# A change to a kernel

A Trainium2 kernel in Tile for eight cores. Each change is traced through the code before it is run; then its result is given, and at the end why.

## The inputs

From the reference program:

~~~python
D_MODEL = 1024
BATCH = 1
SEQ = 256
DEPTH = 2
MEM_LEN = 256
EPS = 1e-6
MIX_WIDTH = D_MODEL
GROUP_WIDTH = MIX_WIDTH // 4
GLA_HEADS = 4
GLA_DV = GROUP_WIDTH // GLA_HEADS
GLA_DK = GLA_DV // 2
GLA_RANK = 16
GLA_TAU = 16.0
GLA_CHUNK = 64
POOL_WINDOWS = (2, 4, 8, 16)
POOL_GROUPS = len(POOL_WINDOWS)
POOL_CG = GROUP_WIDTH // POOL_GROUPS
DSA_HEADS = 4
DSA_DH = GROUP_WIDTH // DSA_HEADS
IDX_HEADS = 8
IDX_DIM = 32
DSA_TOPK_MAX = 256
DSA_QBLOCK = 128
SGU_GROUPS = 4
SGU_CHUNK = 128
SGU_CG = GROUP_WIDTH // SGU_GROUPS
REL_BUCKETS = 32
REL_MAX_DIST = 128
XA_HEADS = 4
XA_DH = 64
D_FF = 2816
N_EXPERTS = 8
TOP_K = 2
D_FF_EXPERT = 3584
IN_SPLITS = (
    GLA_HEADS * GLA_DK, GLA_HEADS * GLA_DK, GROUP_WIDTH, GROUP_WIDTH, GLA_RANK,
    GROUP_WIDTH,
    GROUP_WIDTH, GROUP_WIDTH, GROUP_WIDTH, IDX_HEADS * IDX_DIM, IDX_DIM, IDX_HEADS,
    2 * GROUP_WIDTH,
)
IN_WIDTH = sum(IN_SPLITS)
kernel_name = 'hybrid_parallel_group_block'
F32 = jnp.float32
~~~

The reference program's inputs, by name, type and shape, before any split over the cores:

~~~text
x: bfloat16 [1, 256, 1024]
mem: bfloat16 [1, 256, 1024]
rel_bias: bfloat16 [32, 4]
final_norm: bfloat16 [1024]
norm_mix: bfloat16 [2, 1024]
w_in: bfloat16 [2, 1024, 2616]
gla_wa2: bfloat16 [2, 16, 128]
gla_ba: bfloat16 [2, 128]
gla_norm: bfloat16 [2, 256]
pool_w: bfloat16 [2, 4, 64, 64]
pool_b: bfloat16 [2, 4, 64]
pool_scale: bfloat16 [2, 256]
sgu_ln_g: bfloat16 [2, 256]
sgu_ln_b: bfloat16 [2, 256]
sgu_w: bfloat16 [2, 4, 128, 128]
sgu_b: bfloat16 [2, 4, 128]
w_out: bfloat16 [2, 1024, 1024]
norm_xa: bfloat16 [2, 1024]
norm_mem: bfloat16 [2, 1024]
xa_wq: bfloat16 [2, 1024, 256]
xa_wkv: bfloat16 [2, 1024, 512]
xa_wo: bfloat16 [2, 256, 1024]
norm_ffn: bfloat16 [2, 1024]
ffn_w1: bfloat16 [1, 1024, 2816]
ffn_w3: bfloat16 [1, 1024, 2816]
ffn_w2: bfloat16 [1, 2816, 1024]
router: bfloat16 [1, 1024, 8]
moe_w1: bfloat16 [1, 8, 1024, 3584]
moe_w3: bfloat16 [1, 8, 1024, 3584]
moe_w2: bfloat16 [1, 8, 3584, 1024]
~~~

## The kernel

This version passes the check below. Parts that the changes do not touch are left out, as marked.

~~~python
import math
import numpy as np
import ml_dtypes
import concourse.bass as bass
from concourse import mybir
from concourse.kernels.custom_comms.mesh import (
    tile_mesh_allgather_device,
    tile_mesh_alltoall_device,
    tile_mesh_reducescatter_device,
)
G8 = [list(range(8))]
BF = mybir.dt.bfloat16
F16 = mybir.dt.float16
F32 = mybir.dt.float32
AF = mybir.ActivationFunctionType
OP = mybir.AluOpType
# ... lines 17 to 57 left out
def _pool_band():
    out = np.zeros((8, 128, 2, 128), np.float32)
    for pid in range(8):
        hf, g = pid // 4, pid % 4
        win = (2, 4, 8, 16)[g]
        for i in range(128):
            t = hf * 128 + i
            cnt = min(t + 1, win)
            for s in range(max(0, t - win + 1), t + 1):
# ... lines 67 to 69 left out
def kernel(tc, ins, outs):
# ... lines 71 to 74 left out
    anti = np.fliplr(ident).copy()
# ... lines 76 to 80 left out
    c_bf = nc.inline_tensor(cb.astype(bfn), name="c_bf")
# ... lines 82 to 84 left out
    c_f = nc.inline_tensor(np.concatenate([ident, smask, iota1], axis=1), name="c_f")
# ... lines 86 to 96 left out
    def mkpool(**kw):
        p = tc.tile_pool(**kw)
        pools.append(p)
        return p.__enter__()
    cp = mkpool(name="cp", bufs=1)
    wp = mkpool(name="wp", bufs=1)
    ap = mkpool(name="ap", bufs=1)
    pp = mkpool(name="pp", bufs=8, space=bass.MemoryType.PSUM)
    def ps(name="ps", dt=F32, cols=512, parts=128):
        return pp.tile([128, 512 if dt == F32 else 1024], dt, name=name, tag="b")
# ... lines 107 to 178 stand in the diff
    band = cp.tile([128, 2, 128], BF, name="band")
    nc.sync.dma_start(out=band[:], in_=c_band[bass.ds(pid_s, 1), :, :].rearrange("o p (a t) -> p (o a) t", a=2))
    oh = cp.tile([33, 512], BF, name="oh")
    nc.scalar.dma_start(out=oh[:], in_=c_oh[:, :])
    rb = cp.tile([33, 1], BF, name="rb")
    nc.vector.memset(rb[:], 1.0)
    nc.scalar.dma_start(out=rb[0:32, :], in_=ins["rel_bias"][:, :])
    wa2 = cp.tile([128, 2, 32], BF, name="wa2")
    nc.scalar.dma_start(out=wa2[32:48, :, :], in_=ins["gla_wa2"].rearrange("l r c -> r l c"))
    prm = cp.tile([128, 16], BF, name="prm")
    nc.vector.memset(prm[:], 0.0)
    colw = dict(ba=0, gnorm=2, pb=4, pscale=6)
    nc.scalar.dma_start(out=prm[0:32, 0:2], in_=ins["gla_ba"].rearrange("l c -> c l"))
    nc.scalar.dma_start(out=prm[0:64, 2:4], in_=ins["gla_norm"].rearrange("l c -> c l"))
    nc.scalar.dma_start(out=prm[64:128, 4:6], in_=ins["pool_b"].rearrange("l o c -> c (l o)"))
    nc.scalar.dma_start(out=prm[64:128, 6:8], in_=ins["pool_scale"].rearrange("l c -> c l"))
    prf = cp.tile([128, 16], F32, name="prf")
    nc.vector.tensor_copy(prf[:], prm[:])
    plw = cp.tile([64, 2, 64], BF, name="plw")
    nc.scalar.dma_start(out=plw[:], in_=ins["pool_w"].rearrange("l o c d -> c (l o) d"))
    lng = cp.tile([128, 2, 64], BF, name="lng")
    lnb = cp.tile([128, 2, 64], BF, name="lnb")
    nc.scalar.dma_start(out=lng[:], in_=ins["sgu_ln_g"].rearrange("l c -> (l c)").partition_broadcast(128).rearrange("p (l c) -> p l c", l=2))
    nc.scalar.dma_start(out=lnb[:], in_=ins["sgu_ln_b"].rearrange("l c -> (l c)").partition_broadcast(128).rearrange("p (l c) -> p l c", l=2))
    sgw = cp.tile([128, 2, 128], BF, name="sgw")
    nc.scalar.dma_start(out=sgw[:], in_=ins["sgu_w"].rearrange("l o t s -> t (l o) s"))
    sgb = cp.tile([1, 2, 128], BF, name="sgb")
    nc.scalar.dma_start(out=sgb[:], in_=ins["sgu_b"].rearrange("l o t -> o l t"))
    wkv = cp.tile([128, 2, 8, 64], BF, name="wkv")
    nc.scalar.dma_start(out=wkv[:], in_=ins["xa_wkv"].rearrange("l (k p) c -> p l k c", p=128))
    rtb = cp.tile([128, 8, 8], BF, name="rtb")
# ... lines 210 to 261 stand in the diff
        for l in range(2):
            nc.gpsimd.tensor_tensor(out=wg[:, l], in0=wkv[:, l], in1=bc(gains["norm_mem"][:, l, :].unsqueeze(2), [128, 8, 64]), op=OP.mult)
        for l in range(2):
            p = ps("kvk")
            for k in range(8):
                nc.tensor.matmul(p[0:64, 0:256], wg[:, l, k, :], mn_all[:, :, k, :], start=k == 0, stop=k == 7)
            nc.scalar.copy(kv_k[:, l, :], p[0:64, 0:256])
# ... lines 269 to 272 left out
            nc.scalar.copy(kv_v[:, l].rearrange("p a c -> p (a c)"), p[:, 0:128])
        kA = cp.tile([64, 8, 512], F16, name="kA")
        vA = cp.tile([128, 8, 256], F16, name="vA")
        tile_mesh_allgather_device(tc, kA[:], kv_k[:].rearrange("p l m -> p (l m)"), "R p f -> S p R f", replica_groups=G8)
        tile_mesh_allgather_device(tc, vA[:], kv_v[:].rearrange("p l a c -> p (l a c)"), "R p f -> S p R f", replica_groups=G8)
        return kA, vA
    Tb = cp.tile([128, 256], BF, name="Tb")
    def bias_prep():
        p = ps("bias")
        nc.tensor.matmul(p[0:1, 0:512], rb[0:33, :], oh[0:33, :], start=True, stop=True)
        bv = cp.tile([1, 512], BF, name="bv")
        nc.scalar.copy(bv[:], p[0:1, 0:512])
        nc.sync.dma_start(out=bias_dram[:].unsqueeze(0), in_=bv[:])
        nc.sync.dma_start(out=Tb[:, 0:128], in_=bass.AP(bias_dram, 128, [[1, 128], [1, 128]]))
        nc.sync.dma_start(out=Tb[:, 128:256], in_=bass.AP(bias_dram, (1 - hf_s) * 256, [[1, 128], [1, 128]]))
    sgT = cp.tile([128, 2, 128], BF, name="sgT")
    def sgu_prep():
        for l in range(2):
            p = ps("sgt", BF)
            nc.tensor.transpose(p[:, 0:128], sgw[:, l, :], I_b)
            nc.vector.tensor_tensor(out=sgT[:, l, :], in0=p[:, 0:128], in1=TRIU, op=OP.mult)
    m1 = ins["moe_w1"][0, 0].rearrange("(k p) f -> p k f", p=128)
    m3 = ins["moe_w3"][0, 0].rearrange("(k p) f -> p k f", p=128)
# ... lines 296 to 304 stand in the diff
            t = wp.tile([128, 8, 256], BF, name=f"mp{len(wtiles)}", tag=f"mp{len(wtiles)}")
            pace(nc.sync.dma_start(out=t[:], in_=src[:, :, 256 * i : 256 * i + 256]), after)
            wtiles.append(t[:])
    def prefetch_area(tag, n, after=None):
        big = wp.tile([128, n, 8, 256], BF, name="ma_" + tag, tag=tag)
        for j in range(n):
            src, i = pieces[len(wtiles)]
            pace(nc.sync.dma_start(out=big[:, j], in_=src[:, :, 256 * i : 256 * i + 256]), after)
            wtiles.append(big[:, j])
# ... lines 314 to 320 stand in the diff
            for k in range(8):
                if full:
                    nc.tensor.matmul(p[0:n, 0:256], win[:, k, c0 : c0 + n], hno[:, :, k, :], start=k == 0, stop=k == 7)
                else:
                    nc.tensor.matmul(p[0:n, 0:128], win[:, k, c0 : c0 + n], hh(k), start=k == 0, stop=k == 7)
            return p
        kiT = ap.tile([128, 256], F16, name="kiT")
        p = wst(128, 128, True)
        nc.scalar.copy(kiT[:], p[:, 0:256])
        qiT = ap.tile([128, 2, 128], F16, name="qiT")
        for j in range(2):
            p = wst(512 + 128 * j, 128, False)
# ... lines 333 to 341 stand in the diff
        dts = []
        for i in range(4):
            p = ps("dots")
            for j in range(2):
                nc.tensor.matmul(p[:, 256 * j : 256 * j + 256], qiT[32 * i : 32 * i + 32, j, :], kiT[32 * i : 32 * i + 32, :], start=True, stop=True)
# ... lines 347 to 353 stand in the diff
        z3 = ap.tile([128, 128], F16, name="z3")
        p = wst(256, 128, False)
        nc.scalar.copy(z3[:], p[:, 0:128])
        zt = ap.tile([128, 2, 192], F16, name="zt")
# ... lines 358 to 372 stand in the diff
        st = ap.tile([128, 6], F32, name="st")
        nc.vector.bn_stats(out=st[:], in_=gv[:])
        mv = ap.tile([128, 2], F32, name="mv")
        nc.vector.bn_aggr(out=mv[:], in_=st[:])
        rs = ap.tile([128, 1], F32, name="rs")
        act(rs[:], mv[:, 1:2], AF.Ln, bias=epsc[:])
        act(rs[:], rs[:], AF.Exp, scale=-0.5)
        vn = ap.tile([128, 64], F32, name="vn")
        nc.vector.tensor_scalar(out=vn[:], in0=gv[:, bass.ds(g_v * 64, 64)], scalar1=mv[:, 0:1], scalar2=rs[:], op0=OP.subtract, op1=OP.mult)
        nc.gpsimd.tensor_tensor(out=vn[:], in0=vn[:], in1=lng[:, l, :], op=OP.mult)
        vnb = ap.tile([128, 64], F16, name="vnb")
        nc.gpsimd.tensor_tensor(out=vnb[:], in0=vn[:], in1=lnb[:, l, :], op=OP.add)
        oo = ap.tile([128, 2, 4, 2, 32], F16, name="oo")
        def dst(rows, m, c=0):
            return oo[rows, c, :, m, :]
        def as4(a):
            return a.rearrange("p (s t) -> p s t", s=4)
# ... lines 390 to 392 left out
        pTs = ap.tile([64, 128], F16, name="pTs")
        nc.scalar.copy(pTs[:], pw[0:64, 0:128])
        py = ps("pooly")
        nc.tensor.matmul(py[64:128, 0:128], plw[:, l, :], pTs[:], start=True, stop=True)
        nc.vector.tensor_scalar(out=dst(slice(64, 128), 0), in0=as4(py[64:128, 0:128]), scalar1=prf[64:128, 4 + l : 5 + l], scalar2=prf[64:128, 6 + l : 7 + l], op0=OP.add, op1=OP.mult)
        pm = ps("sgum")
        nc.tensor.matmul(pm[64:128, 0:128], vnb[:], sgT[:, l, :], start=True, stop=False)
        nc.tensor.matmul(pm[64:128, 0:128], ONE[0:1, 0:64], sgb[:, l, :], start=False, stop=True)
        nc.vector.tensor_tensor(out=dst(slice(64, 128), 1), in0=as4(pm[64:128, 0:128]), in1=as4(gu[64:128, :]), op=OP.mult)
# ... lines 402 to 404 left out
        act(ab[:], pl[0:32, 0:256], AF.Abs, bias=prf[0:32, l : l + 1])
        act(ab[:], ab[:], AF.Exp, scale=-1.0)
        act(ab[:], ab[:], AF.Ln, bias=ONEc[0:32, :])
        la = ap.tile([32, 256], F32, name="la", tag="la")
        nc.vector.tensor_scalar(out=la[:], in0=pl[0:32, 0:256], scalar1=prf[0:32, l : l + 1], scalar2=0.0, op0=OP.add, op1=OP.min)
        nc.vector.tensor_tensor(out=la[:], in0=la[:], in1=ab[:], op=OP.subtract)
        cs = ap.tile([32, 256], F32, name="cs", tag="cs")
        nc.vector.tensor_tensor_scan(out=cs[:], data0=SMASK[0:32, :], data1=la[:], initial=0.0, op0=OP.mult, op1=OP.add)
        eb = ap.tile([32, 256], F32, name="eb")
        act(eb[:], cs[:], AF.Exp, scale=1.0 / 16)
        enb = ap.tile([32, 256], F32, name="enb")
        act(enb[:], cs[:], AF.Exp, scale=-1.0 / 16)
        qt = ap.tile([32, 128], BF, name="qt")
        nc.vector.scalar_tensor_tensor(out=qt[:], in0=z3[0:32, :], scalar=32.0 ** -0.5, in1=eb[:, 0:128], op0=OP.mult, op1=OP.mult)
        kt = ap.tile([32, 256], F32, name="kt")
        nc.vector.tensor_tensor(out=kt[:], in0=z1[0:32, :], in1=enb[:], op=OP.mult)
# ... lines 421 to 429 left out
        nc.scalar.copy(kdt[:].rearrange("p a c -> p (a c)"), pkd[:, 0:64])
# ... lines 431 to 436 left out
        nc.scalar.copy(s1[:], pkvA[0:32, 0:64])
        nc.vector.scalar_tensor_tensor(out=s1[:], in0=s1[:], scalar=eb[:, 255:256], in1=pkvB[0:32, 0:64], op0=OP.mult, op1=OP.add)
        sa = ap.tile([32, 64], F16, name="sa")
        nc.vector.tensor_scalar(out=sa[:], in0=s1[:], scalar1=HF[0:32, :], scalar2=1.0, op0=OP.mult, op1=OP.mult)
        sb = ap.tile([32, 64], F16, name="sb")
        nc.vector.scalar_tensor_tensor(out=sb[:], in0=sa[:], scalar=eb[:, 63:64], in1=pkvA[0:32, 64:128], op0=OP.mult, op1=OP.add)
        pat = ps("att")
        nc.tensor.matmul(pat[:, 0:128], kth[:], qt[:], start=True, stop=True)
        att = ap.tile([128, 128], F16, name="att")
        nc.vector.tensor_tensor(out=att[:], in0=pat[:, 0:128], in1=BLK, op=OP.mult)
# ... lines 447 to 450 left out
        osq = ap.tile([64, 128], F16, name="osq")
        act(osq[:], po[0:64, 0:128], AF.Square)
        pms = ps("glams")
        nc.tensor.matmul(pms[0:64, 0:128], ONE[0:64, 0:64], osq[:], start=True, stop=True)
        orr = ap.tile([64, 128], F32, name="orr")
        act(orr[:], pms[0:64, 0:128], AF.Ln, bias=epsc[0:64, :], scale=1.0 / 64)
        act(orr[:], orr[:], AF.Exp, scale=-0.5)
        nc.vector.tensor_tensor(out=orr[:], in0=orr[:], in1=gs[:], op=OP.mult)
        nc.vector.tensor_tensor(out=dst(slice(0, 64), 0), in0=as4(po[0:64, 0:128]), in1=as4(orr[:]), op=OP.mult)
        m8 = ap.tile([128, 8], F32, name="m8")
        cur = sc
        for r in range(8):
            nc.vector.max(out=m8[:], in_=cur[:])
            nc.vector.match_replace(out=scw[:], in_to_replace=m8[:], in_values=cur[:], imm_value=-3e30)
            cur = scw
        pen = ap.tile([128, 256], F32, name="pen", tag="cs")
        nc.vector.tensor_scalar(out=pen[:], in0=scw[:], scalar1=-2e30, scalar2=-240000.0, op0=OP.is_gt, op1=OP.mult)
# ... lines 468 to 471 left out
        nc.vector.tensor_tensor(out=lm[:], in0=plg[:, 0:256], in1=pen[:], op=OP.add)
        prob = softmax(lm[:])
        pT = ps("pT", F16)
        for a in range(2):
            nc.tensor.transpose(pT[:, 128 * a : 128 * a + 128], prob[:, 128 * a : 128 * a + 128], I_h[:])
        pTs2 = ap.tile([128, 2, 128], F16, name="pTs2")
        nc.vector.tensor_copy(pTs2[:].rearrange("p a c -> p (a c)"), pT[:, 0:256])
# ... lines 479 to 486 stand in the diff
        nc.vector.tensor_reduce(out=mx[:], in_=lg, axis=AX.X, op=OP.max)
        nc.vector.tensor_scalar(out=mx[:], in0=mx[:], scalar1=-0.125, scalar2=1.0, op0=OP.mult, op1=OP.mult)
        e = ap.tile([128, 256], F32, name="sm_e", tag="ab")
        sm = ap.tile([128, 1], F32, name="sm_s", bufs=2)
        act(e[:], lg, AF.Exp, bias=mx[:], scale=0.125, accum_out=sm[:])
        nc.vector.reciprocal(out=sm[:], in_=sm[:])
        prob = ap.tile([128, 256], F16, name="sm_p", bufs=1)
        nc.vector.tensor_scalar(out=prob[:], in0=e[:], scalar1=sm[:], scalar2=1.0, op0=OP.mult, op1=OP.mult)
        return prob
    def out_proj(oo, wout):
# ... lines 497 to 503 stand in the diff
            for g in range(4):
                for m in range(2):
                    nc.tensor.matmul(p[:, 32 * c : 32 * c + 32], wout[:, g, m, 128 * c : 128 * c + 128], osel[:, g, m, :], start=n == 0, stop=n == 7)
                    n += 1
        return nc.vector.tensor_tensor(out=hT[:].rearrange("p k t -> p (k t)"), in0=hT[:].rearrange("p k t -> p (k t)"), in1=p[:, 0:256], op=OP.add)
    def cross(l, xw, kA, vA):
        wq, wo = xw
        hq = rms(hT, gains["norm_xa"][:, l, :], "hn_xa")
        p = ps("xq")
        for h in range(4):
            for k in range(8):
                nc.tensor.matmul(p[0:64, 32 * h : 32 * h + 32], wq[:, k, 64 * h : 64 * h + 64], hq[:, k, :], start=k == 0, stop=k == 7)
        qs = ap.tile([64, 128], F16, name="xqs")
        nc.scalar.copy(qs[:], p[0:64, 0:128])
        plg = ps("xlg")
        for h in range(4):
            nc.tensor.matmul(plg[32 * h : 32 * h + 32, 0:256], qs[:, 32 * h : 32 * h + 32], kA[:, h, 256 * l : 256 * l + 256], start=True, stop=True, tile_position=(0, 32 * h))
        prob = softmax(plg[:, 0:256])
        pT = ps("xpT", F16)
        for a in range(2):
            nc.tensor.transpose(pT[:, 128 * a : 128 * a + 128], prob[:, 128 * a : 128 * a + 128], I_h[:])
        pTs = ap.tile([128, 2, 128], F16, name="xpTs")
        nc.vector.tensor_copy(pTs[:].rearrange("p a c -> p (a c)"), pT[:, 0:256])
        po = ps("xo")
        for h in range(4):
            r = slice(64 * (h % 2), 64 * (h % 2) + 64)
            c = slice(32 * (h // 2), 32 * (h // 2) + 32)
            for a in range(2):
                v = vA[:, 4 + h, 128 * l + 64 * a : 128 * l + 64 * a + 64]
                nc.tensor.matmul(po[r, c], v, pTs[:, a, 32 * h : 32 * h + 32], start=a == 0, stop=a == 1)
        os_ = ap.tile([128, 2, 32], F16, name="xos")
        nc.scalar.copy(os_[:].rearrange("p a t -> p (a t)"), po[:, 0:64])
        p = ps("xwo")
        for c in range(8):
            for a in range(2):
# ... lines 539 to 547 stand in the diff
        if eng == 0:
# ... lines 549 to 575 stand in the diff
            for j in range(2):
                c = 2 * c2 + j
                for a, n in ((0, 128), (1, 128), (2, 96)):
                    nc.tensor.matmul(p[:, 256 * j : 256 * j + 256], f2[0:n, a, 128 * c : 128 * c + 128], acts[0:n, a, :], start=a == 0, stop=a == 2)
            evac_part(part, p, c2, c2 % 2)
        return part
    bias_prep()
# ... lines 583 to 617 stand in the diff
    lgt = ap.tile([32, 8], F32, name="lgt")
    nc.vector.tensor_copy(lgt[:], pr[0:32, 0:8])
    rm8 = ap.tile([32, 8], F32, name="rm8")
    nc.vector.max(out=rm8[:], in_=lgt[:])
    nm1 = ap.tile([32, 1], F32, name="nm1")
    nc.vector.tensor_scalar(out=nm1[:], in0=rm8[:, 0:1], scalar1=-1.0, scalar2=1.0, op0=OP.mult, op1=OP.mult)
    re = ap.tile([32, 8], F32, name="re")
    act(re[:], lgt[:], AF.Exp, bias=nm1[:])
    rsel = ap.tile([32, 8], F32, name="rsel")
    rsm = ap.tile([32, 1], F32, name="rsm")
    nc.vector.scalar_tensor_tensor(out=rsel[:], in0=lgt[:], scalar=rm8[:, 1:2], in1=re[:], op0=OP.is_ge, op1=OP.mult, accum_out=rsm[:])
# ... lines 629 to 647 stand in the diff
    nc.vector.tensor_copy(mskb[:], msk[:])
    psl = ps("slot")
    nc.tensor.matmul(psl[:, 0:2], STRI, mskb[:], start=True, stop=False)
    nc.tensor.matmul(psl[:, 1:2], ONE, mskb[:, 0:1], start=False, stop=True)
    slot = ap.tile([128, 2], F32, name="slot")
    nc.vector.scalar_tensor_tensor(out=slot[:], in0=psl[:, 0:2], scalar=1.0, in1=msk[:], op0=OP.add, op1=OP.mult)
    def moe_pass(base, part, first_pass):
        sel = ap.tile([128, 2, CAP], BF, name="sel")
        selg = ap.tile([128, 2, CAP], BF, name="selg")
        for a in range(2):
            nc.vector.tensor_scalar(out=sel[:, a, :], in0=IOTA1[:, base : base + CAP], scalar1=slot[:, a : a + 1], scalar2=1.0, op0=OP.is_equal, op1=OP.mult)
            nc.vector.tensor_scalar(out=selg[:, a, :], in0=IOTA1[:, base : base + CAP], scalar1=slot[:, a : a + 1], scalar2=gate[:, a : a + 1], op0=OP.is_equal, op1=OP.mult)
        xg = ap.tile([128, 8, CAP], BF, name="xg", tag="t2c")
        for h in range(2):
            p = ps("xg")
            for k in range(4):
                for a in range(2):
                    nc.tensor.matmul(p[:, CAP * k : CAP * k + CAP], hntok[:, a, 128 * (4 * h + k) : 128 * (4 * h + k) + 128], sel[:, a, :], start=a == 0, stop=a == 1)
            d = xg[:, 4 * h : 4 * h + 4, :].rearrange("p k c -> p (k c)")
            if h == 0:
                nc.scalar.copy(d, p[:, 0:512])
            else:
                nc.vector.tensor_copy(d, p[:, 0:512])
        pg = ps("pg", BF)
        for a in range(2):
# ... lines 673 to 678 stand in the diff
            for j in range(2):
                w = wtiles[2 * (f // 2) + j]
                for k in range(8):
                    nc.tensor.matmul(p[:, CAP * j : CAP * j + CAP], w[:, k, 128 * (f % 2) : 128 * (f % 2) + 128], xg[:, k, :], start=k == 0, stop=k == 7)
            s = ap.tile([128, CAP], F32, name="msilu", bufs=3)
            act(s[:], p[:, 0:CAP], AF.Silu)
            nc.vector.tensor_tensor(out=ac[:, f, :], in0=s[:], in1=p[:, CAP : 2 * CAP], op=OP.mult)
        ys = ap.tile([128, 1024], BF, name="ys", tag="t2b")
        p0, p1 = ps("y0"), ps("y1")
        for f in range(28):
            for j, p in ((0, p0), (1, p1)):
                nc.tensor.matmul(p[:, 0:512], ac[:, f, :], w2[f][:, 512 * j : 512 * j + 512], start=f == 0, stop=f == 27)
        nc.scalar.copy(ys[:, 0:512], p0[:, 0:512])
        nc.vector.tensor_copy(ys[:, 512:1024], p1[:, 0:512])
        for c2 in range(4):
            p = ps("my")
            for j in range(2):
                c = 2 * c2 + j
                nc.tensor.matmul(p[:, 256 * j : 256 * j + 256], ys[:, 128 * c : 128 * c + 128], pgs[:], start=True, stop=True)
# ... lines 698 to 714 stand in the diff
    for p in reversed(pools):
        p.__exit__(None, None, None)
~~~

## The check

Each version is built for the chip and then run in the instruction-level simulator with its race detector on. The run must end, and the outputs must be finite and agree with the reference within bounds. A version can fail by a data race, a semaphore race, a deadlock, NaN or inf, wrong values, a read of memory that it has not written, or a refusal by the build. The simulator fills memory that was never written with NaN and refuses most reads of bytes that still belong to an earlier tile. Tile gives a tile its slot at its first write; tiles of one tag take their slots in the order in which the code first writes them, while other ready work may be reordered; a deadlock over slots is found when the kernel is built.

## Change 1, to the kernel above

~~~diff
--- before.py
+++ after.py
@@ -107,72 +107,146 @@
     pid_s = nc.sync.partition_id()
     g_s = nc.sync.snap(pid_s % 4)
     hf_s = nc.sync.snap(pid_s // 4)
-    hf_v = nc.vector.snap(nc.vector.partition_id() // 4)
-    pid_p = nc.gpsimd.partition_id()
-    hf_p = nc.gpsimd.snap(pid_p // 4)
-    g_v = nc.vector.snap(nc.vector.partition_id() % 4)
+    pid_v = nc.vector.partition_id()
+    hf_v = nc.vector.snap(pid_v // 4)
+    hf_a = nc.scalar.snap(nc.scalar.partition_id() // 4)
+    g_v = nc.vector.snap(pid_v % 4)
     xt = ap.tile([32, 1024], BF, name="xt", tag="t2a")
     nc.sync.dma_start(out=xt[:], in_=ins["x"][0])
-    mt = ap.tile([32, 1024], BF, name="mt", tag="t2b")
-    nc.scalar.dma_start(out=mt[:], in_=ins["mem"][0])
     cbt = cp.tile([128, 768], BF, name="cbt")
-    nc.scalar.dma_start(out=cbt[:], in_=c_bf[:, :])
+    nc.scalar.dma_start(out=cbt[:, 0:128], in_=c_bf[:, 0:128])
+    grow = cp.tile([72, 128], BF, name="grow")
+    for i, nm in enumerate(("norm_mix", "norm_xa", "norm_ffn", "norm_mem")):
+        nc.scalar.dma_start(out=grow[16 * i : 16 * i + 16, :], in_=ins[nm].rearrange("l (k p) -> (l k) p", p=128))
+    nc.scalar.dma_start(out=grow[64:72, :], in_=ins["final_norm"].rearrange("(k p) -> k p", p=128))
     I_b, J_b, BLK, TRIU, STRI, ONE = (cbt[:, i * 128 : (i + 1) * 128] for i in range(6))
-    I_h = cp.tile([128, 128], F16, name="I_h")
-    nc.vector.tensor_copy(I_h[:], I_b)
-    cft = cp.tile([128, 640], F32, name="cft")
-    nc.scalar.dma_start(out=cft[:], in_=c_f[:, :])
-    I_f, SMASK, IOTA1 = cft[:, 0:128], cft[:, 128:384], cft[:, 384:640]
-    gains = {}
-    for nm in ("norm_mix", "norm_xa", "norm_ffn", "norm_mem"):
-        t = cp.tile([128, 2, 8], BF, name="g_" + nm)
-        nc.scalar.dma_start(out=t[:], in_=ins[nm].rearrange("l (k p) -> p l k", p=128))
-        gains[nm] = t
-    t = cp.tile([128, 8], BF, name="g_final")
-    nc.scalar.dma_start(out=t[:], in_=ins["final_norm"].rearrange("(k p) -> p k", p=128))
-    g_final = t
     epsc = cp.tile([128, 1], F32, name="epsc")
     nc.vector.memset(epsc[:], EPS)
     ONEc = cp.tile([128, 1], F32, name="onec")
     nc.vector.memset(ONEc[:], 1.0)
+    ones_h = cp.tile([128, 128], F16, name="ones_h")
+    nc.vector.memset(ones_h[:], 1.0)
+    gT = cp.tile([128, 72], BF, name="gT")
+    gains = {nm: gT[:, 16 * i : 16 * i + 16].rearrange("p (l k) -> p l k", l=2) for i, nm in enumerate(("norm_mix", "norm_xa", "norm_ffn", "norm_mem"))}
+    g_final = gT[:, 64:72]
+    def bc(a, shape):
+        return a.to_broadcast(shape)
+    def pace(d, after):
+        for i in after if isinstance(after, (list, tuple)) else (after,):
+            if i is not None:
+                tc.add_manual_dep(d.ins, i.ins.name, mybir.DependencyInfo(mybir.DependencyClass.Sync, mybir.DependencyReason.DATA), reason="pace")
     OFF = dict(aq=0, ak=128, av=256, ag=512, lr=768, bu=784, cq=1040, ck=1296, cv=1552, qi=1808, ki=2064, wi=2096, du=2104, dv=2360)
-    WIN = 1224
-    def load_win(l):
+    WIN = 1256
+    def load_win(l, first=None, rest=None):
         w = wp.tile([128, 8, WIN], BF, name=f"win{l}", tag="win")
         src = ins["w_in"][l]
-        def ld(c0, start, n):
-            nc.sync.dma_start(out=w[:, :, c0 : c0 + n], in_=src[:, start if isinstance(start, int) else bass.ds(start, n)][:, 0:n].rearrange("(k p) c -> p k c", p=128) if not isinstance(start, int) else src[:, start : start + n].rearrange("(k p) c -> p k c", p=128))
-        for j in range(4):
-            ld(128 + 32 * j, OFF["ki"], 32)
-        ld(512, OFF["qi"], 256)
-        ld(64, g_s * 64 + OFF["ck"], 64)
-        ld(0, g_s * 32 + OFF["ak"], 32)
-        ld(32, OFF["lr"], 32)
-        ld(256, g_s * 32 + OFF["aq"], 64)
-        ld(320, g_s * 64 + OFF["cq"], 64)
-        ld(384, g_s * 64 + OFF["ag"], 64)
-        ld(448, g_s * 64 + OFF["du"], 64)
-        ld(768, g_s * 64 + OFF["av"], 64)
-        ld(832, g_s * 64 + OFF["cv"], 64)
-        ld(896, g_s * 64 + OFF["bu"], 64)
-        ld(960, OFF["dv"], 256)
-        ld(1216, OFF["wi"], 8)
+        def ld(c0, start, n, after=None):
+            v = src[:, start : start + n] if isinstance(start, int) else src[:, bass.ds(start, n)]
+            i = nc.sync.dma_start(out=w[:, :, c0 : c0 + n], in_=v.rearrange("(k p) c -> p k c", p=128))
+            if after is not None:
+                pace(i, after)
+        ld(512, OFF["qi"], 296, first)
+        ld(808, OFF["dv"], 256, first)
+        nc.vector.tensor_copy(w[:, :, 128:256].rearrange("p k (j c) -> p k j c", j=4), bc(w[:, :, 768:800].unsqueeze(2), [128, 8, 4, 32]))
+        r = rest() if callable(rest) else rest
+        ld(64, g_s * 64 + OFF["ck"], 64, r)
+        ld(0, g_s * 32 + OFF["ak"], 32, r)
+        ld(32, OFF["lr"], 32, r)
+        ld(256, g_s * 32 + OFF["aq"], 64, r)
+        ld(320, g_s * 64 + OFF["cq"], 64, r)
+        ld(1064, g_s * 64 + OFF["av"], 64, r)
+        ld(1128, g_s * 64 + OFF["cv"], 64, r)
+        ld(1192, g_s * 64 + OFF["bu"], 64, r)
+        ld(384, g_s * 64 + OFF["ag"], 64, r)
+        ld(448, g_s * 64 + OFF["du"], 64, r)
         return w
-    def load_wout(l):
+    def load_wout(l, after=None):
         w = wp.tile([128, 4, 2, 1024], BF, name=f"wout{l}", tag="wout")
         src = ins["w_out"][l].rearrange("(m h g p) c -> h m p g c", m=2, h=2, g=4, p=64)
         for m in range(2):
             for h in range(2):
-                nc.sync.dma_start(out=w[64 * h : 64 * h + 64, :, m, :], in_=src[h, m])
+                pace(nc.sync.dma_start(out=w[64 * h : 64 * h + 64, :, m, :], in_=src[h, m]), after)
         return w
-    def load_xw(l):
+    def load_xw(l, after=None):
         w = wp.tile([128, 4096], BF, name=f"xw{l}", tag="xw")
         wq = w[:, 0:2048].rearrange("p (k c) -> p k c", k=8)
         wo = w[:, 2048:4096].rearrange("p (k c) -> p k c", k=2)
-        nc.sync.dma_start(out=wq, in_=ins["xa_wq"][l].rearrange("(k p) c -> p k c", p=128))
-        nc.sync.dma_start(out=wo, in_=ins["xa_wo"][l].rearrange("(k p) c -> p k c", p=128))
+        pace(nc.sync.dma_start(out=wq, in_=ins["xa_wq"][l].rearrange("(k p) c -> p k c", p=128)), after)
+        pace(nc.sync.dma_start(out=wo, in_=ins["xa_wo"][l].rearrange("(k p) c -> p k c", p=128)), after)
         return wq, wo
-    win0 = load_win(0)
+    hT = cp.tile([128, 8, 32], F32, name="hT")
+    seg = {"load": None, "ops": []}
+    TABLE = (AF.Exp, AF.Ln, AF.Gelu_apprx_tanh, AF.Tanh, AF.Silu)
+    def nosync(frm, to):
+        tc.add_manual_dep(frm.ins, to.ins.name, mybir.DependencyInfo(mybir.DependencyClass.NoSync, mybir.DependencyReason.DATA), reason="order")
+    def act_set(name):
+        i = nc.scalar.preload_act_table_set(name)
+        for o in seg["ops"]:
+            nosync(i, o)
+        seg["ops"] = []
+        seg["load"] = i
+    def act(out, in_, f, bias=None, scale=None, **kw):
+        i = act_raw(out, in_, f, bias, scale, **kw)
+        if f in TABLE:
+            nosync(i, seg["load"])
+            seg["ops"].append(i)
+        return i
+    def act_raw(out, in_, f, bias=None, scale=None, **kw):
+        a = dict(kw)
+        if bias is not None:
+            a["bias"] = bias
+        if scale is not None:
+            a["scale"] = scale
+        return nc.scalar.activation(out, in_, f, **a)
+    done = {}
+    def rms(src, gain, name, out_dt=F16):
+        sq = ap.tile([128, 8, 32], F16, name="rms_sq", bufs=2)
+        act(sq[:], src[:], AF.Square)
+        p = ps("rms_ps")
+        for k in range(8):
+            nc.tensor.matmul(p[:, 0:32], ones_h[:], sq[:, k, :], start=k == 0, stop=k == 7)
+        hg = src
+        if gain is not None:
+            hg = ap.tile([128, 8, 32], F32, name="rms_hg", tag="rms_hg", bufs=2)
+            nc.vector.tensor_tensor(out=hg[:], in0=src[:], in1=bc(gain.unsqueeze(2), [128, 8, 32]), op=OP.mult)
+        ln = ap.tile([128, 32], F32, name="rms_ln", bufs=2)
+        act(ln[:], p[:, 0:32], AF.Ln, bias=epsc[:], scale=1.0 / 1024)
+        act(ln[:], ln[:], AF.Exp, scale=-0.5)
+        o = ap.tile([128, 8, 32], out_dt, name=name, bufs=1)
+        done["rms"] = nc.vector.tensor_tensor(out=o[:], in0=hg[:], in1=bc(ln[:].unsqueeze(1), [128, 8, 32]), op=OP.mult)
+        return o
+    def warm(src, n):
+        p = ps("warm")
+        v = src[:].rearrange("p k t -> p (k t)")
+        for _ in range(n):
+            nc.tensor.matmul(p[:, 0:256], ones_h[:], v, start=True, stop=True)
+    def tin(src, dst):
+        p = ps("tin", BF)
+        for k in range(8):
+            nc.tensor.transpose(p[:, 32 * k : 32 * k + 32], src[:, 128 * k : 128 * k + 128], I_b[0:32, 0:32])
+        nc.vector.tensor_copy(dst[:].rearrange("p k t -> p (k t)"), p[:, 0:256])
+    def gather_hn(hn, name):
+        o = ap.tile([128, 8, 8, 32], F16, name="hn_all", tag="hn_all", bufs=1)
+        tile_mesh_allgather_device(tc, o[:].rearrange("p r k t -> p r (k t)"), hn[:].rearrange("p k t -> p (k t)"), "R p f -> S p R f", replica_groups=G8)
+        return o
+    act_set("natural_log_exp_and_others")
+    tin(xt, hT)
+    pgt = ps("gT", BF)
+    nc.tensor.transpose(pgt[:, 0:72], grow[:], I_b[0:72, 0:72])
+    nc.vector.tensor_copy(gT[:], pgt[:, 0:72])
+    hn = rms(hT, gains["norm_mix"][:, 0, :], "hn_mix")
+    rms0 = done["rms"]
+    win0 = load_win(0, None, rms0)
+    hn_all = gather_hn(hn, "mix0")
+    warm(hn, 10)
+    nc.scalar.dma_start(out=cbt[:, 128:768], in_=c_bf[:, 128:768])
+    cft = cp.tile([128, 640], F32, name="cft")
+    nc.scalar.dma_start(out=cft[:], in_=c_f[:, :])
+    I_f, SMASK, IOTA1 = cft[:, 0:128], cft[:, 128:384], cft[:, 384:640]
+    I_h = cp.tile([128, 128], F16, name="I_h")
+    nc.vector.tensor_copy(I_h[:], I_b)
+    mt = ap.tile([32, 1024], BF, name="mt", tag="t2b")
+    nc.scalar.dma_start(out=mt[:], in_=ins["mem"][0])
     hft = cp.tile([128, 258], F32, name="hft")
     nc.sync.dma_start(out=hft[:], in_=c_hf[bass.ds(hf_s, 1), :, :].rearrange("o p c -> p (o c)"))
     CAUS, HF, NHF = hft[:, 0:256], hft[:, 256:257], hft[:, 257:258]
@@ -210,52 +284,14 @@
     nc.scalar.dma_start(out=rtb[:], in_=ins["router"][0].rearrange("(k p) e -> p k e", p=128))
     rtf = cp.tile([128, 8, 8], F32, name="rtf")
     nc.vector.tensor_copy(rtf[:], rtb[:])
-    def bc(a, shape):
-        return a.to_broadcast(shape)
-    hT = cp.tile([128, 8, 32], F32, name="hT")
-    def act(out, in_, f, bias=None, scale=None, **kw):
-        a = dict(kw)
-        if bias is not None:
-            a["bias"] = bias
-        if scale is not None:
-            a["scale"] = scale
-        return nc.scalar.activation(out, in_, f, **a)
-    def rms(src, gain, name, out_dt=F16):
-        sq = ap.tile([128, 8, 32], F16, name="rms_sq", bufs=2)
-        act(sq[:], src[:], AF.Square)
-        p = ps("rms_ps")
-        for k in range(8):
-            nc.tensor.matmul(p[:, 0:32], ONE, sq[:, k, :], start=k == 0, stop=k == 7)
-        hg = src
-        if gain is not None:
-            hg = ap.tile([128, 8, 32], F32, name="rms_hg", tag="rms_hg", bufs=2)
-            nc.vector.tensor_tensor(out=hg[:], in0=src[:], in1=bc(gain.unsqueeze(2), [128, 8, 32]), op=OP.mult)
-        ln = ap.tile([128, 32], F32, name="rms_ln", bufs=2)
-        act(ln[:], p[:, 0:32], AF.Ln, bias=epsc[:], scale=1.0 / 1024)
-        act(ln[:], ln[:], AF.Exp, scale=-0.5)
-        o = ap.tile([128, 8, 32], out_dt, name=name, bufs=1)
-        nc.vector.tensor_tensor(out=o[:], in0=hg[:], in1=bc(ln[:].unsqueeze(1), [128, 8, 32]), op=OP.mult)
-        return o
-    def tin(src, dst):
-        p = ps("tin", BF)
-        for k in range(8):
-            nc.tensor.transpose(p[:, 32 * k : 32 * k + 32], src[:, 128 * k : 128 * k + 128], I_b[0:32, 0:32])
-        nc.vector.tensor_copy(dst[:].rearrange("p k t -> p (k t)"), p[:, 0:256])
-    def gather_hn(hn, name):
-        o = ap.tile([128, 8, 8, 32], F16, name="hn_all", tag="hn_all", bufs=1)
-        tile_mesh_allgather_device(tc, o[:].rearrange("p r k t -> p r (k t)"), hn[:].rearrange("p k t -> p (k t)"), "R p f -> S p R f", replica_groups=G8)
-        return o
-    tin(xt, hT)
-    hn = rms(hT, gains["norm_mix"][:, 0, :], "hn_mix")
-    hn_all = gather_hn(hn, "mix0")
-    mT = cp.tile([128, 8, 32], F32, name="mT")
-    tin(mt, mT)
-    mn = rms(mT, None, "mn")
-    mn_all = ap.tile([128, 8, 8, 32], F16, name="mn_all", tag="part")
-    tile_mesh_allgather_device(tc, mn_all[:].rearrange("p r k t -> p r (k t)"), mn[:].rearrange("p k t -> p (k t)"), "R p f -> S p R f", replica_groups=G8)
     kv_k = cp.tile([64, 2, 256], F16, name="kv_k")
     kv_v = cp.tile([128, 2, 2, 64], F16, name="kv_v")
     def kv_compute():
+        mT = ap.tile([128, 8, 32], F32, name="mT")
+        tin(mt, mT)
+        mn = rms(mT, None, "mn")
+        mn_all = ap.tile([128, 8, 8, 32], F16, name="mn_all", tag="part")
+        tile_mesh_allgather_device(tc, mn_all[:].rearrange("p r k t -> p r (k t)"), mn[:].rearrange("p k t -> p (k t)"), "R p f -> S p R f", replica_groups=G8)
         wg = cp.tile([128, 2, 8, 64], F16, name="wkvg")
         mnc = ap.tile([128, 8, 256], F16, name="mnc", tag="hn_all")
         nc.gpsimd.tensor_copy(mnc[:].rearrange("p k (r t) -> p k r t", r=8), mn_all[:].rearrange("p r k t -> p k r t"))
@@ -296,9 +332,6 @@
     m2 = ins["moe_w2"][0, 0].rearrange("(f p) c -> p f c", p=128)
     pieces = [(src, i) for i in range(14) for src in (m1, m3)]
     wtiles = []
-    def pace(d, after):
-        if after is not None:
-            tc.add_manual_dep(d.ins, after.ins.name, mybir.DependencyInfo(mybir.DependencyClass.Sync, mybir.DependencyReason.DATA), reason="pace")
     def prefetch(n, after=None):
         for _ in range(n):
             src, i = pieces[len(wtiles)]
@@ -314,7 +347,7 @@
     def mixers(l, hn_all, win):
         hno = ap.tile([128, 2, 8, 128], F16, name="hno")
         first = nc.vector.tensor_copy(hno[:, 0].rearrange("p k (r t) -> p k r t", r=4), hn_all[:, bass.ds(hf_v * 4, 4), :, :].rearrange("p r k t -> p k r t"))
-        nc.vector.tensor_copy(hno[:, 1].rearrange("p k (r t) -> p k r t", r=4), hn_all[:, bass.ds(4 - hf_v * 4, 4), :, :].rearrange("p r k t -> p k r t"))
+        nc.scalar.copy(hno[:, 1].rearrange("p k (r t) -> p k r t", r=4), hn_all[:, bass.ds(4 - hf_a * 4, 4), :, :].rearrange("p r k t -> p k r t"))
         hh = lambda k: hno[:, 0, k, :]
         def wst(c0, n, full):
             p = ps("z")
@@ -333,9 +366,9 @@
             nc.vector.tensor_copy(qiT[:, j, :], p[:, 0:128])
         pn2 = ps("n2")
         for k in range(8):
-            nc.tensor.matmul(pn2[:, 0:264], hh(k), win[:, k, 960:1224], start=k == 0, stop=k == 7)
+            nc.tensor.matmul(pn2[:, 0:264], hh(k), win[:, k, 800:1064], start=k == 0, stop=k == 7)
         wi = ap.tile([128, 8], F32, name="wi")
-        nc.vector.tensor_copy(wi[:], pn2[:, 256:264])
+        nc.vector.tensor_copy(wi[:], pn2[:, 0:8])
         sc = ap.tile([128, 256], F32, name="sc")
         scw = ap.tile([128, 256], F32, name="scw")
         rl = ap.tile([128, 4, 512], F32, name="rl", tag="ac")
@@ -347,7 +380,13 @@
             act(rl[:, i, :], p[:, 0:512], AF.Relu)
         for h in range(8):
             i, j = h % 4, h // 4
-            nc.vector.scalar_tensor_tensor(out=sc[:], in0=rl[:, i, 256 * j : 256 * j + 256], scalar=wi[:, h : h + 1], in1=CAUS if h == 0 else sc[:], op0=OP.mult, op1=OP.add)
+            r = rl[:, i, 256 * j : 256 * j + 256]
+            if h == 1:
+                nc.vector.tensor_scalar(out=scw[:], in0=r, scalar1=wi[:, h : h + 1], scalar2=1.0, op0=OP.mult, op1=OP.mult)
+            else:
+                acc = sc if h % 2 == 0 else scw
+                nc.vector.scalar_tensor_tensor(out=acc[:], in0=r, scalar=wi[:, h : h + 1], in1=CAUS if h == 0 else acc[:], op0=OP.mult, op1=OP.add)
+        nc.vector.tensor_tensor(out=sc[:], in0=sc[:], in1=scw[:], op=OP.add)
         z1 = ap.tile([128, 256], F16, name="z1")
         p = wst(0, 128, True)
         nc.scalar.copy(z1[:], p[:, 0:256])
@@ -358,15 +397,17 @@
         for a in range(2):
             p = ps("n1")
             for k in range(8):
-                nc.tensor.matmul(p[:, 0:192], hno[:, a, k, :], win[:, k, 768:960], start=k == 0, stop=k == 7)
+                nc.tensor.matmul(p[:, 0:192], hno[:, a, k, :], win[:, k, 1064:1256], start=k == 0, stop=k == 7)
             nc.scalar.copy(zt[:, a, :], p[:, 0:192])
         p4 = wst(384, 128, False)
         gv = ap.tile([128, 256], F32, name="gv")
-        act(gv[:], pn2[:, 0:256], AF.Gelu_apprx_tanh)
+        act_set("gelu_apprx_tanh_and_others")
+        act(gv[:], pn2[:, 8:264], AF.Gelu_apprx_tanh)
         gu = ap.tile([128, 128], F32, name="gu")
         act(gu[64:128, :], p4[64:128, 0:128], AF.Gelu_apprx_tanh)
         tg = ap.tile([64, 128], F32, name="tg")
         act(tg[:], p4[0:64, 0:128], AF.Tanh, scale=0.5)
+        act_set("natural_log_exp_and_others")
         gs = ap.tile([64, 128], F32, name="gs")
         nc.vector.scalar_tensor_tensor(out=gs[:], in0=tg[:], scalar=1.0, in1=p4[0:64, 0:128], op0=OP.add, op1=OP.mult)
         nc.vector.tensor_scalar(out=gs[:], in0=gs[:], scalar1=prf[0:64, 2 + l : 3 + l], scalar2=0.5, op0=OP.mult, op1=OP.mult)
@@ -479,8 +520,10 @@
         pc = ps("dsao")
         for a in range(2):
             nc.tensor.matmul(pc[0:64, 0:128], zt[:, a, 64:128], pTs2[:, a, :], start=a == 0, stop=a == 1)
-        nc.vector.tensor_copy(dst(slice(0, 64), 1), as4(pc[0:64, 0:128]))
-        nc.gpsimd.tensor_copy(oo[:, 1], oo[:, 0])
+        nc.gpsimd.tensor_copy(oo[64:128, 1], oo[64:128, 0])
+        nc.gpsimd.tensor_copy(dst(slice(0, 64), 0, 1), dst(slice(0, 64), 0, 0))
+        nc.vector.tensor_copy(dst(slice(0, 64), 1, 0), as4(pc[0:64, 0:128]))
+        nc.scalar.copy(dst(slice(0, 64), 1, 1), as4(pc[0:64, 0:128]))
         return oo, first
     def softmax(lg):
         mx = ap.tile([128, 1], F32, name="sm_mx", bufs=2)
@@ -497,7 +540,7 @@
         rec = ap.tile([128, 8, 2, 32], F16, name="orec")
         tile_mesh_alltoall_device(tc, rec[:].rearrange("p r m t -> p r (m t)"), oo[:].rearrange("p c s m t -> p (c s) (m t)"), replica_groups=G8)
         osel = ap.tile([128, 4, 2, 32], F16, name="osel")
-        nc.vector.tensor_copy(osel[:], rec[:, bass.ds(hf_v * 4, 4), :, :])
+        done["osel"] = nc.vector.tensor_copy(osel[:], rec[:, bass.ds(hf_v * 4, 4), :, :])
         p = ps("wo")
         for c in range(8):
             n = 0
@@ -539,9 +582,12 @@
                 nc.tensor.matmul(p[:, 32 * c : 32 * c + 32], wo[:, a, 128 * c : 128 * c + 128], os_[:, a, :], start=a == 0, stop=a == 1)
         return nc.vector.tensor_tensor(out=hT[:].rearrange("p k t -> p (k t)"), in0=hT[:].rearrange("p k t -> p (k t)"), in1=p[:, 0:256], op=OP.add)
     def reduce_add(part):
-        rsum = ap.tile([128, 256], BF, name="rsum")
-        tile_mesh_reducescatter_device(tc, rsum[:], part[:].rearrange("p s k t -> p s (k t)"), "R p S f -> S p f", replica_groups=G8)
-        nc.vector.tensor_tensor(out=hT[:].rearrange("p k t -> p (k t)"), in0=hT[:].rearrange("p k t -> p (k t)"), in1=rsum[:], op=OP.add)
+        rec = ap.tile([128, 8, 256], BF, name="prec", tag="hn_all")
+        tile_mesh_alltoall_device(tc, rec[:], part[:].rearrange("p s k t -> p s (k t)"), replica_groups=G8)
+        p = ps("rsum")
+        for r in range(8):
+            nc.tensor.matmul(p[:, 0:256], I_b, rec[:, r, :], start=r == 0, stop=r == 7)
+        return nc.vector.tensor_tensor(out=hT[:].rearrange("p k t -> p (k t)"), in0=hT[:].rearrange("p k t -> p (k t)"), in1=p[:, 0:256], op=OP.add)
     def evac_part(part, p, c2, eng):
         src = p[:, 0:512].rearrange("p (c s t) -> p c s t", c=2, s=8)
         d = part[:, :, 2 * c2 : 2 * c2 + 2, :].rearrange("p s c t -> p c s t")
@@ -549,27 +595,30 @@
             nc.scalar.copy(d, src)
         else:
             nc.vector.tensor_copy(d, src)
-    def load_ffn():
+    def load_ffn(after=None):
         w = wp.tile([128, 8704], BF, name="ffn", tag="ffn")
         f1 = w[:, 0:2816].rearrange("p (k f) -> p k f", k=8)
         f3 = w[:, 2816:5632].rearrange("p (k f) -> p k f", k=8)
         f2 = w[:, 5632:8704].rearrange("p (a c) -> p a c", a=3)
-        nc.sync.dma_start(out=f1, in_=ins["ffn_w1"][0].rearrange("(k p) f -> p k f", p=128))
-        nc.sync.dma_start(out=f3, in_=ins["ffn_w3"][0].rearrange("(k p) f -> p k f", p=128))
-        nc.sync.dma_start(out=f2[:, 0:2, :], in_=ins["ffn_w2"][0, 0:256, :].rearrange("(a p) c -> p a c", p=128))
-        nc.sync.dma_start(out=f2[0:96, 2, :], in_=ins["ffn_w2"][0, 256:352, :])
+        pace(nc.sync.dma_start(out=f1, in_=ins["ffn_w1"][0].rearrange("(k p) f -> p k f", p=128)), after)
+        pace(nc.sync.dma_start(out=f3, in_=ins["ffn_w3"][0].rearrange("(k p) f -> p k f", p=128)), after)
+        pace(nc.sync.dma_start(out=f2[:, 0:2, :], in_=ins["ffn_w2"][0, 0:256, :].rearrange("(a p) c -> p a c", p=128)), after)
+        pace(nc.sync.dma_start(out=f2[0:96, 2, :], in_=ins["ffn_w2"][0, 256:352, :]), after)
         return f1, f3, f2
     def dense_ffn(hn_all, fw):
         f1, f3, f2 = fw
+        act_set("silu_and_others")
         acts = ap.tile([128, 3, 256], BF, name="facts")
         for a, n in ((0, 128), (1, 128), (2, 96)):
             p = ps("fh")
             for j, w in ((0, f1), (1, f3)):
                 for k in range(8):
-                    nc.tensor.matmul(p[0:n, 256 * j : 256 * j + 256], w[:, k, 128 * a : 128 * a + n], hn_all[:, :, k, :], start=k == 0, stop=k == 7)
+                    done["ffn"] = nc.tensor.matmul(p[0:n, 256 * j : 256 * j + 256], w[:, k, 128 * a : 128 * a + n], hn_all[:, :, k, :], start=k == 0, stop=k == 7)
+                    done.setdefault("ffn0", done["ffn"])
             s = ap.tile([128, 256], F32, name="fsilu", tag="rms_hg", bufs=2)
             act(s[0:n, :], p[0:n, 0:256], AF.Silu)
             nc.vector.tensor_tensor(out=acts[0:n, a, :], in0=s[0:n, :], in1=p[0:n, 256:512], op=OP.mult)
+        act_set("natural_log_exp_and_others")
         part = ap.tile([128, 8, 8, 32], BF, name="part", tag="part")
         for c2 in range(4):
             p = ps("fy")
@@ -583,35 +632,38 @@
     sgu_prep()
     oo, first = mixers(0, hn_all, win0)
     kA, vA = kv_compute()
-    wout0 = load_wout(0)
-    xw0 = load_xw(0)
-    fw = load_ffn()
-    win1 = load_win(1)
+    wout0 = load_wout(0, first)
+    xw0 = load_xw(0, first)
+    fw = load_ffn(first)
     out_proj(oo, wout0)
-    wout1 = load_wout(1)
-    i = cross(0, xw0, kA, vA)
-    xw1 = load_xw(1)
-    prefetch(4, i)
+    win1 = load_win(1, done["osel"], done["osel"])
+    cross(0, xw0, kA, vA)
     hn = rms(hT, gains["norm_ffn"][:, 0, :], "hn_ffn")
     hn_all = gather_hn(hn, "ffn0")
+    warm(hn, 10)
     part = dense_ffn(hn_all, fw)
+    wout1 = load_wout(1, done["ffn0"])
     reduce_add(part)
     hn = rms(hT, gains["norm_mix"][:, 1, :], "hn_mix")
     hn_all = gather_hn(hn, "mix1")
+    warm(hn, 10)
     oo, first = mixers(1, hn_all, win1)
-    prefetch(10, first)
-    prefetch_area("ffn", 4, first)
-    prefetch_area("win", 4, first)
+    xw1 = load_xw(1, first)
+    prefetch(12, first)
     out_proj(oo, wout1)
-    i = cross(1, xw1, kA, vA)
-    prefetch_area("wout", 4, i)
-    prefetch_area("xw", 2, i)
-    w2 = []
-    for j in range(14):
-        t = wp.tile([128, 2, 1024], BF, name=f"w2_{j}", tag=f"mp{j}")
-        nc.sync.dma_start(out=t[:], in_=m2[:, 2 * j : 2 * j + 2, :])
-        w2 += [t[:, 0, :], t[:, 1, :]]
+    prefetch(2, done["osel"])
+    prefetch_area("ffn", 4, done["osel"])
+    cross(1, xw1, kA, vA)
+    act_set("natural_log_exp_and_others")
     hnf = rms(hT, gains["norm_ffn"][:, 1, :], "hn_moe", F32)
+    hnh = ap.tile([128, 8, 32], F16, name="hnh")
+    nc.scalar.copy(hnh[:], hnf[:])
+    hnt = ap.tile([32, 1040], F16, name="hnt", tag="t2a")
+    p = ps("hnt", F16)
+    for k in range(8):
+        nc.tensor.transpose(p[0:32, 128 * k : 128 * k + 128], hnh[:, k, :], I_h[:])
+    nc.scalar.copy(hnt[:, 0:512], p[0:32, 0:512])
+    nc.vector.tensor_copy(hnt[:, 512:1024], p[0:32, 512:1024])
     pr = ps("rt")
     for k in range(8):
         nc.tensor.matmul(pr[0:32, 0:8], hnf[:, k, :], rtf[:, k, :], start=k == 0, stop=k == 7)
@@ -629,19 +681,20 @@
     nc.vector.reciprocal(out=rsm[:], in_=rsm[:])
     gsend = ap.tile([32, 8], F32, name="gsend")
     nc.vector.tensor_scalar(out=gsend[:], in0=rsel[:], scalar1=rsm[:], scalar2=1.0, op0=OP.mult, op1=OP.mult)
+    nc.vector.tensor_copy(hnt[:, 1024:1040], gsend[:].bitcast(F16))
+    hntok = ap.tile([128, 2, 1040], F16, name="hntok", tag="hn_all")
+    tile_mesh_allgather_device(tc, hntok[:], hnt[:], "R (a p) f -> S (R p) a f", replica_groups=G8, sizes={"a": 2, "p": 16})
     gate = ap.tile([128, 2], F32, name="gate")
-    tile_mesh_alltoall_device(tc, gate[:], gsend[:], "R (a p) S -> S (R p) a", replica_groups=G8, sizes={"a": 2, "p": 16})
-    hnt = ap.tile([32, 1024], BF, name="hnt", tag="t2a")
-    for h in range(2):
-        p = ps("hnt")
-        for k in range(4):
-            nc.tensor.transpose(p[0:32, 128 * k : 128 * k + 128], hnf[:, 4 * h + k, :], I_f)
-        if h == 0:
-            nc.scalar.copy(hnt[:, 0:512], p[0:32, 0:512])
-        else:
-            nc.vector.tensor_copy(hnt[:, 512:1024], p[0:32, 0:512])
-    hntok = ap.tile([128, 2, 1024], BF, name="hntok", tag="hn_all")
-    tile_mesh_allgather_device(tc, hntok[:], hnt[:], "R (a p) f -> S (R p) a f", replica_groups=G8, sizes={"a": 2, "p": 16})
+    gall = hntok[:, :, 1024:1040].bitcast(F32)
+    got = nc.vector.tensor_copy(gate[:].unsqueeze(2), gall[:, :, bass.ds(pid_v, 1)])
+    prefetch_area("win", 4, got)
+    prefetch_area("wout", 4, got)
+    prefetch_area("xw", 2, got)
+    w2 = []
+    for j in range(14):
+        t = wp.tile([128, 2, 1024], BF, name=f"w2_{j}", tag=f"mp{j}")
+        nc.sync.dma_start(out=t[:], in_=m2[:, 2 * j : 2 * j + 2, :])
+        w2 += [t[:, 0, :], t[:, 1, :]]
     msk = ap.tile([128, 2], F32, name="msk")
     nc.vector.tensor_scalar(out=msk[:], in0=gate[:], scalar1=0.0, scalar2=1.0, op0=OP.is_gt, op1=OP.mult)
     mskb = ap.tile([128, 2], BF, name="mskb")
@@ -673,6 +726,7 @@
             nc.tensor.transpose(pg[:, 128 * a : 128 * a + 128], selg[:, a, :], I_b)
         pgs = ap.tile([128, 256], BF, name="pgs")
         nc.scalar.copy(pgs[:].rearrange("c (r a q) -> c a r q", r=8, a=2), pg[:, 0:256].rearrange("c (a r q) -> c a r q", a=2, r=8))
+        act_set("silu_and_others")
         ac = ap.tile([128, 28, CAP], BF, name="ac", tag="ac")
         for f in range(28):
             p = ps("mh")
@@ -698,17 +752,15 @@
             evac_part(part, p, c2, c2 % 2)
     part = ap.tile([128, 8, 8, 32], BF, name="part", tag="part")
     moe_pass(0, part, True)
+    act_set("natural_log_exp_and_others")
     reduce_add(part)
-    hf_ = rms(hT, g_final[:, :], "hn_fin", F32)
+    hf_ = rms(hT, g_final[:, :], "hn_fin", BF)
     ot = ap.tile([32, 1024], BF, name="ot", tag="t2a")
-    for h in range(2):
-        p = ps("ot")
-        for k in range(4):
-            nc.tensor.transpose(p[0:32, 128 * k : 128 * k + 128], hf_[:, 4 * h + k, :], I_f)
-        if h == 0:
-            nc.scalar.copy(ot[:, 0:512], p[0:32, 0:512])
-        else:
-            nc.vector.tensor_copy(ot[:, 512:1024], p[0:32, 0:512])
+    p = ps("ot", BF)
+    for k in range(8):
+        nc.tensor.transpose(p[0:32, 128 * k : 128 * k + 128], hf_[:, k, :], I_b)
+    nc.scalar.copy(ot[:, 0:512], p[0:32, 0:512])
+    nc.vector.tensor_copy(ot[:, 512:1024], p[0:32, 512:1024])
     oall = wp.tile([32, 8, 1024], BF, name="oall", tag="wout")
     tile_mesh_allgather_device(tc, oall[:], ot[:], "R p f -> S p R f", replica_groups=G8)
     nc.sync.dma_start(out=outs[0][0].rearrange("(r t) d -> t r d", r=8), in_=oall[:])
~~~

### Trace

1. The hunks, in order.
 - Setup: `pid_v` and `hf_a` are new. `cbt` loads in two parts. `grow`/`gT` replace five gain loads. `ones_h` is new. `WIN` goes from 1224 to 1256, with a new column map. `pace` takes lists, and `act_set` adds table loads. `rms`, `tin` and `gather_hn` move up, and `warm` is new.
 - `kv_compute`: `mT` and `mn_all` move inside.
 - `mixers`: one copy goes to ScalarE, the `win` columns change, `sc` is split over `scw`, and `oo` gets four writes.
 - `reduce_add`: an alltoall into `prec` (tag `hn_all`) and eight matmuls.
 - FFN, prefetch and pacing are reordered.
 - Router: gates travel inside `hnt`/`hntok`, now 1040 wide in F16. The final transpose uses BF.

2. Column map. `ld(512, OFF["qi"], 296)` takes source 1808..2104: qi 256, ki 32 (2064), wi 8 (2096). They land at 512..768, 768..800 and 800..808. `ld(808, OFF["dv"], 256)` ends at 1064. `win[:, k, 800:1064]` is therefore wi then dv, matching `pn2[:, 0:8]` and `pn2[:, 8:264]`. The copies of ki at 128:256 come from `w[:, :, 768:800]` broadcast four times, the layout the four old loads gave. ak 0, lr 32, ck 64, aq 256, cq 320, ag 384, du 448, av 1064, cv 1128 and bu 1192..1256 fill the rest. `zt` reads 1064:1256, which is av, cv, bu as before. No column is read unwritten.

3. Gains. Four tensors give 16 rows each as `(l k)`, and the final norm fills rows 64..72, so all 72 rows of `grow` are written before the transpose. The output is `pgt[:, 0:72]`, BF in and out. View i, split `(l k)`, with `[:, 0, :]` gives [128, 8], the old shape. The transpose needs only `I_b`, loaded by the first part of `cbt`. `TRIU`, `BLK`, `STRI` and `ONE` come from the second DMA, issued before any printed reader.

4. Do the table loads form a cycle or leave a gap? `nosync(frm, to)` makes `frm` follow `to`, the same argument order as `pace`. An activation follows its load, and the next load follows every listed activation. Every edge points back in code order, so no cycle exists. The segments are Exp/Ln, Gelu/Tanh, Exp/Ln, Silu, Exp/Ln, and so on; each contains at least one listed activation, so successive loads are chained. Relu, Abs, Square and copies are unlisted; the Trainium skill says cheap functions such as relu, copy and abs sit in every set. It does not say in so many words that Tanh is in `gelu_apprx_tanh_and_others`; the rest of that point stays unread.

5. Slots. Tag `hn_all`: mix0, `mnc`, ffn0, `prec`, mix1, `hntok`, `prec`. Each predecessor's last reader stands before the successor's first write: dense FFN matmuls before the first `prec`, `hntok` matmuls in `moe_pass` before the second. Tag `part`: `mn_all`, dense part, MoE part; likewise. Tag `t2a`: `xt`, `hnt`, `ot`. Tag `win`: `win0`, `win1`, prefetch area. `win1` waits for mixers(0), whose results feed `osel`, on which its DMAs are also paced; both are earlier.

6. Does pacing deadlock? `rms0` depends on `xt`, `grow` and the first `cbt` piece, none behind the paced sync loads except `xt`, which is issued earlier on sync. The VectorE copy in `load_win(1, ...)` waits for a DMA waiting on `osel`, an earlier VectorE instruction. `wout1` waits on `ffn0`, whose operands `fw` and `hn_all` precede it. `got` needs the `hntok` gather, now written before the `w2` DMAs, so their wait on `mp` slots cannot hold it back by code order. The pieces total 12 + 2 + 4 + 4 + 4 + 2 = 28, equal to `pieces`, and the `mp` tags run 0..13 before `w2` reuses them.

7. `mixers` arithmetic. h = 0 writes `sc` with CAUS; h = 1 writes `scw` by a plain product. h = 2, 4, 6 add to `sc` and 3, 5, 7 to `scw`; then `sc += scw`. `scw` is later overwritten by `match_replace` at r = 0, reading `sc`. The sum is the same eight terms plus CAUS.

8. `oo`. Rows 64..128 of c = 1 copy both m. Rows 0..64 get m = 0, c = 1 from c = 0; m = 1 is written by VectorE at c = 0 and ScalarE at c = 1. All parts are covered. Both engines read the bank of `pc`; the Trainium skill calls two engines on one bank and quadrant a collision even for two reads, but Tile serialises a same-bank pair within one tensor. GpSimd touches only SBUF here. The same serialising covers the paired evacuations of `hnt` and `ot`.

9. `reduce_add`. `rec[:, r, :]` is [128, 256] BF; I_b times each, r = 0 with start and r = 7 with stop, sums eight parts in one bank of 256 fp32. That equals the reduce-scatter, with fp32 accumulation. `warm` writes a PSUM tile nobody reads, ten overwriting groups in TensorE order; it releases its slot after the last.

10. Gates. `gsend` [32, 8] F32 viewed as F16 is [32, 16], filling `hnt[:, 1024:1040]`. After the gather `(R p) a f`, byte 2048 of a 2080-byte row is 4-aligned, so `gall` is [128, 2, 8] F32. `bass.ds(pid_v, 1)` picks this core's expert, the element the old alltoall delivered. MoE matmuls read only columns 0..1024.

11. Is the F16 copy of fp32 bits safe? VectorE may convert this copy through fp32. The high halves (about 0x3Exx or 0x3Fxx) are finite F16. A low half has an all-ones exponent with chance near 1/32, so among 512 nonzero gates about 16 are NaN or inf patterns. A quieted payload would change only mantissa bit 9, a relative 2^-14 or so, harmless numerically. Subnormal flushing is equally small. What remains is whether the check objects to such an intermediate when viewed as F16; the Trainium skill does not say, and nothing printed decides it.

12. Space. `win` grows 512 B and the `hn_all` tag 64 B; `hnh` adds 512 B. `rsum` (512 B) and half of `hn_fin` go, and `mT` moves between pools. Growth is small and the total cannot be formed. `hf_p` and `pid_p` vanish; no printed line still uses them, and the left-out lines are not guessed at.

13. Weighing. No printed line gives a certain fault. The riskiest new access is the F16-viewed gate copy, whose bits are read back only through `.bitcast(F32)` in `gall`, which closes the value question; a NaN check on that intermediate is the residual risk, ahead of unseen names and table-set contents. The forecast is a pass.

Verdict before the run: it passes the check (chance of passing: 69 in 100).

### Result

The version produced NaN or inf.

~~~text
concourse.bass_interp.WorkerFailure: Worker process crashed during simulation: 1 (exit code 1), 2 (exit code 1), 3 (exit code 1), 4 (exit code 1), 5 (exit code 1), 6 (exit code 1), 7 (exit code 1), 8 (exit code 1)
Worker 1 raised bass_rust.NonfiniteError: gsend_1550 has 5 nan elements, 0.9765625%
(The other workers' errors are in this exception's `raised`, and on stderr.)
~~~

## Trying a fix

Step 11 found it. The message's 5 nan elements, 0.9765625%, are of 512, and `gsend`, [32, 8] F32, has 512 elements only when read as F16, as in `gsend[:].bitcast(F16)`. The repair keeps such patterns out of the F16 row altogether, because the gather moves it too: each gate goes as two finite F16 numbers, value and remainder.

~~~diff
--- before.py
+++ after.py
@@ -682,9 +682,11 @@
     gsend = ap.tile([32, 8], F32, name="gsend")
     nc.vector.tensor_scalar(out=gsend[:], in0=rsel[:], scalar1=rsm[:], scalar2=1.0, op0=OP.mult, op1=OP.mult)
-    nc.vector.tensor_copy(hnt[:, 1024:1040], gsend[:].bitcast(F16))
+    nc.vector.tensor_copy(hnt[:, 1024:1032], gsend[:])
+    nc.vector.tensor_tensor(out=hnt[:, 1032:1040], in0=gsend[:], in1=hnt[:, 1024:1032], op=OP.subtract)
     hntok = ap.tile([128, 2, 1040], F16, name="hntok", tag="hn_all")
     tile_mesh_allgather_device(tc, hntok[:], hnt[:], "R (a p) f -> S (R p) a f", replica_groups=G8, sizes={"a": 2, "p": 16})
     gate = ap.tile([128, 2], F32, name="gate")
-    gall = hntok[:, :, 1024:1040].bitcast(F32)
+    gall = ap.tile([128, 2, 8], F32, name="gall")
+    nc.vector.tensor_tensor(out=gall[:], in0=hntok[:, :, 1024:1032], in1=hntok[:, :, 1032:1040], op=OP.add)
     got = nc.vector.tensor_copy(gate[:].unsqueeze(2), gall[:, :, bass.ds(pid_v, 1)])
     prefetch_area("win", 4, got)
~~~

Gates lie between 0 and 1, so the F16 value and its remainder are finite, and their sum keeps about 22 bits, more than the BF `selg` holds. An unselected gate stays exactly 0, so `msk` keeps its meaning unless a chosen gate is below F16's smallest number. The row stays 1040 wide and all of it is written. `gall` adds 64 bytes per partition. The main risk is a later fault that the early stop hid, in the MoE pass or the final output. Chance of passing: 84 in 100.

The patched version passed the check.

The pass confirms that the F16 view of `gsend` was the fault, and the patch cures it; the patched version was not run on a chip. The cause says the repair "keeps such patterns out of the F16 row altogether": no run tests whether the gather needs that. The try's "about 22 bits" holds for gates of about 1/8 and more; below that the remainder is a subnormal F16 number and fewer bits are kept. Given up are the gates' exact fp32 bits and a copy-free `gall`; the gates still travel inside `hnt`.

## Why change 1 failed

The deciding rule, from the message and the check's "NaN or inf" clause: an operand that a VectorE instruction reads is tested in the dtype it is read as, even where every value is finite in its own dtype. Before the change nothing read `gsend` under another dtype: its own alltoall sent it as F32.

On a chip only the checker objects, as far as the printed code shows: the copied bits are used only through `.bitcast(F32)`, and a changed low half moves a gate by under one percent (not run).

The trace in hindsight. Step 11 reached the right place and misjudged it. It predicted "about 16 are NaN or inf patterns" over 512 nonzero gates, about two per core, then closed with "nothing printed decides it". The stated check points the other way: it lists NaN or inf as a failure of its own, without limiting it to the outputs, and `tensor_copy` reads an operand typed F16. A tally of two expected patterns per core on eight cores made a clean run very unlikely.

Step 13 then let `.bitcast(F32)` in `gall` close "the value question", though that later read cannot hide an operand already read as F16. Step 11's harm estimate also covered only quieting and subnormal flushing; a replaced NaN could also change the sign bit of the low half, a relative error near 2^-8, still small.

Recounted, the byte figures that step 12 gives and the 28 pieces of step 6 hold; step 12 leaves out `grow`, `ones_h` and the 32 B that `hnt` adds to tag `t2a`, which had no part in the failure. The patched version passed, so the early stop hid no second fault that the check finds.

To carry over. When a change views fp32 data as F16 in an operand that a VectorE instruction reads, estimate how many halves have an all-ones exponent, the low halves above all: the simulator tests the operand as the viewed type, even if every fp32 value is finite.
